# A change to a kernel

A Trainium2 kernel in Tile. Each change is traced through the code before it is run; then its result is given, and at the end why.

## The inputs

From the reference program:

~~~python
D_MODEL = 1024
BATCH = 1
SEQ = 1024
DEPTH = 1
D_MIX = D_MODEL
D_MLSTM = D_MIX // 2
D_SSM = D_MIX - D_MLSTM
MLSTM_HEADS = 4
MLSTM_DV = D_MLSTM // MLSTM_HEADS
MLSTM_DQK = MLSTM_DV // 2
MLSTM_CHUNK = 128
QK_CONV = 5
SSM_GROUP = 16
SSM_GROUPS = D_SSM // SSM_GROUP
SSM_STATE = 64
D_FF = 2816
N_SUB = 3
DEEP_ALPHA = (2.0 * DEPTH) ** 0.25
DEEP_BETA = (8.0 * DEPTH) ** -0.25
LN_EPS = 1e-5
F_BIAS_LO = 3.0
F_BIAS_HI = 6.0
LOG_STEP_MIN = math.log(1e-3)
LOG_STEP_MAX = math.log(1e-1)
Q_COLS = MLSTM_HEADS * MLSTM_DQK
K_COLS = MLSTM_HEADS * MLSTM_DQK
V_COLS = D_MLSTM
O_COLS = D_MLSTM
IG_COLS = 2 * MLSTM_HEADS
FG_COLS = 2 * MLSTM_HEADS
U_COLS = D_SSM
SPLIT_POINTS = (Q_COLS, Q_COLS + K_COLS, Q_COLS + K_COLS + V_COLS,
                Q_COLS + K_COLS + V_COLS + O_COLS,
                Q_COLS + K_COLS + V_COLS + O_COLS + IG_COLS,
                Q_COLS + K_COLS + V_COLS + O_COLS + IG_COLS + FG_COLS)
_first_inputs = setup_inputs
~~~

The reference program's inputs, by name, type and shape:

~~~text
x: float32 [1, 1024, 1024]
c: float32 [1, 1024]
w_ada: float32 [1, 1024, 9216]
b_ada: float32 [1, 9216]
ffn1_w_up: float32 [1, 1024, 5632]
ffn1_w_down: float32 [1, 2816, 1024]
ln1_g: float32 [1, 1024]
ln1_b: float32 [1, 1024]
w_in: float32 [1, 1024, 2064]
b_in: float32 [1, 2064]
qk_conv_w: float32 [1, 5, 512]
qk_conv_b: float32 [1, 512]
mlstm_norm_g: float32 [1, 512]
ssm_lam_re: float32 [1, 2, 32, 64]
ssm_lam_im: float32 [1, 2, 32, 64]
ssm_log_step: float32 [1, 2, 32]
ssm_b_re: float32 [1, 32, 64, 16]
ssm_b_im: float32 [1, 32, 64, 16]
ssm_c_re: float32 [1, 2, 32, 16, 64]
ssm_c_im: float32 [1, 2, 32, 16, 64]
ssm_d: float32 [1, 512]
ssm_glu_w: float32 [1, 512, 512]
ssm_glu_b: float32 [1, 512]
ssm_norm_g: float32 [1, 512]
w_out: float32 [1, 1024, 1024]
ln2_g: float32 [1, 1024]
ln2_b: float32 [1, 1024]
ffn2_w_up: float32 [1, 1024, 5632]
ffn2_w_down: float32 [1, 2816, 1024]
ln3_g: float32 [1, 1024]
ln3_b: float32 [1, 1024]
~~~

## The kernel

This version passes the check below. Parts that the changes do not touch are left out, as marked.

~~~python
import math
from contextlib import ExitStack
import concourse.bass as bass
import concourse.tile as tile
from concourse import mybir
F32 = mybir.dt.float32
F32R = mybir.dt.float32r
I32 = mybir.dt.int32
AF = mybir.ActivationFunctionType
OP = mybir.AluOpType
AX = mybir.AxisListType
PSUM = bass.MemoryType.PSUM
DRAM = bass.MemoryType.DRAM
D = 1024
S = 1024
# ... lines 16 to 31 left out
def mm3(nc, out, ah, al, bh, bl, first, last, more=False):
# ... lines 33 to 188 left out
class Stream:
# ... lines 190 to 194 left out
    def add(self, src, n, uses=1):
# ... lines 196 to 207 left out
        K, V = self.K, self.K.nc.any
# ... lines 209 to 230 left out
    def add_left(self, a11, a12, a21, a22, p, kept, hold):
        src = {"a11": a11, "a12": a12, "a21": a21, "a22": a22}
        names = {5: ("a21", "a22"), 6: ("a11",), 3: ("a12",), 1: (), 7: ("a21",), 2: ("a12",), 4: ("a22",)}[p]
        load = () if hold and p in (7, 2, 4) else names
        def fn(c):
            V, r = self.K.nc.any, dict(zip(load, self.raws.pop(c)))
# ... lines 237 to 259 left out
        self.chunks.append((tuple(src[n] for n in load), 512, fn))
# ... lines 261 to 270 left out
    def load(self, lim):
        while self.nl <= min(lim, len(self.chunks) - 1):
            srcs, n, _ = self.chunks[self.nl]
            if self.nl > self.ns and self.K.slots + len(srcs) > NSLOT - 1:
                break
            rs = []
            for src in srcs:
                r = self.K.S()
                self.K.nc.sync.dma_start(r[:, :n], src)
                rs.append(r)
            self.raws[self.nl] = rs
            self.nl += 1
    def ensure(self, c):
        while self.ns <= min(c + AHEAD_SPLIT, len(self.chunks) - 1):
            if self.ns > c and self.K.slots + SPARE > NSLOT:
                break
            self.load(self.ns)
            self.chunks[self.ns][2](self.ns)
            self.ns += 1
        self.load(c + AHEAD_SPLIT + AHEAD_LOAD)
# ... lines 291 to 309 left out
class Kern:
    def __init__(self, ctx, tc, I, O, phases=("ffn1", "mixer", "ffn2")):
        self.tc, self.nc, self.I, self.O, self.phases = tc, Clock(self, tc.nc), I, O, phases
        self.slots, self.tight, self.empty = 0, False, [0.0] * NSLOT
        ctx.enter_context(tc.manual_schedule())
        per = ctx.enter_context(tc.tile_pool(name="per", bufs=1))
        self.sb = ctx.enter_context(tc.tile_pool(name="sb", bufs=1))
        self.ps = ctx.enter_context(tc.tile_pool(name="ps", bufs=1, space=PSUM))
        dr = ctx.enter_context(tc.tile_pool(name="dram", bufs=1, space=DRAM))
# ... lines 319 to 323 left out
        self.R = [[None, None] for _ in range(KD)]
        self.Mh = [[None, None] for _ in range(KD)]
        self.Ml = [[None, None] for _ in range(KD)]
        self.ident = per.tile([128, 128], F32, name="ident")
        self.meanw = per.tile([128, 128], F32, name="meanw")
        self.one = per.tile([128, 1], F32, name="one")
        self.vec = per.tile([128, sum(w for _, w in VECS)], F32, name="vec")
# ... lines 331 to 343 left out
        self.Wd = dr.tile([8, 2, 128, 512], F32, name="Wd")
# ... lines 345 to 355 left out
    def S(self, shape=(128, 512), dt=F32):
        t = self.sb.tile(list(shape), dt, name="s", tag="s", bufs=NSLOT)
        return Ref(t, Slot(self, t.tensor.name))
# ... lines 359 to 363 left out
    def bank(self, hold=False):
# ... lines 365 to 416 left out
    def refill(self, lane):
        nc = self.nc
        for _ in range(8):
# ... lines 420 to 462 left out
    def settle(self, lane):
        for b in [b for b, hold in lane.banks.items() if not hold and b in self.live]:
            if not any(b in op.r or b in op.w for op in lane.q if not callable(op)):
                self.give(b)
                del lane.banks[b]
# ... lines 468 to 483 left out
    def run_jobs(self):
        jobs, st = self.jobs, self.st
        np_ = 0
        for i, j in enumerate(jobs):
# ... lines 488 to 496 left out
            for _ in j.run():
                self.pump()
    def consts(self):
        nc, I = self.nc, self.I
# ... lines 501 to 514 left out
    def ada(self, js):
        nc = self.nc
        todo = [(j, y) for j in js for y in range(2)]
        def load(j, y):
            return [self.ada_load(j, 4 * y + x) for x in range(4)]
        nxt = load(*todo[0])
# ... lines 521 to 529 left out
        for i, (j, y) in enumerate(todo):
            w, nxt = nxt, load(*todo[i + 1]) if i + 1 < len(todo) else None
            yield
            pb = self.bank()
            for x in range(4):
                for kc in range(KD):
                    c = slice(kc % 4 * 32, kc % 4 * 32 + 32)
                    nc.tensor.matmul(pb[c, x * 128:x * 128 + 128], self.cpad[:, kc, :], w[x][kc // 4][:, kc % 4, :],
                                     start=x == 0 and kc < 4, stop=x == 3 and kc >= 4)
            del w
# ... lines 540 to 547 left out
            del acc
# ... lines 549 to 557 left out
        V = self.nc.vector
        s1 = self.Gp[sub]
        V.tensor_scalar(s1, self.mod(sub, 1), 1.0, None, op0=OP.add)
        V.tensor_tensor(self.Bp[sub], s1, self.v[b], op=OP.mult)
        V.tensor_tensor(self.Bp[sub], self.Bp[sub], self.mod(sub, 0), op=OP.add)
        V.tensor_tensor(s1, s1, self.v[g], op=OP.mult)
# ... lines 564 to 568 left out
    def rsqrt(self, y, v, t):
        V = self.nc.vector
        V.tensor_scalar(y.bitcast(I32), v.bitcast(I32), -0.5, 1597463007.0, op0=OP.mult, op1=OP.add)
        for _ in range(3):
# ... lines 573 to 575 left out
    def ln(self, h, g, b, sub, flag):
        nc = self.nc
        V, A, n = nc.vector, nc.any, HT
# ... lines 579 to 591 left out
        V.tensor_tensor(s0, s0, s1, op=OP.add)
        nc.tensor.matmul(pm, self.meanw, s0, start=True, stop=True)
        del s0, s1
# ... lines 595 to 612 left out
        del q, x, sq
# ... lines 614 to 621 left out
        for k in range(KD):
# ... lines 623 to 626 left out
            del m
# ... lines 628 to 638 left out
    def up_jobs(self, w_up, f0, n, sub, skip=0, afirst=0, drains=((), ()), halves=(0, 1)):
# ... lines 640 to 646 left out
        def job(i, u, h, cs):
            def run():
                pt = self.bank()
                ws = [st.get(c) for c in cs]
                for k in range(KD):
                    wh, wl = ws[k // 4]
                    c = slice((k % 4) * 128, (k % 4 + 1) * 128)
# ... lines 654 to 682 left out
    def hidden(self, sub, f, h, x):
        nc, V = self.nc, self.nc.any
# ... lines 685 to 698 left out
        t1, t2, t4 = (self.S() for _ in range(3))
        V.tensor_tensor(t1, b12, b11, op=OP.subtract)
        put(5, t1)
        V.tensor_tensor(t2, b22, t1, op=OP.subtract)
        put(6, t2)
        V.tensor_tensor(b12, b22, b12, op=OP.subtract)
        put(7, b12)
        V.tensor_tensor(t4, b21, t2, op=OP.subtract)
        put(4, t4)
    def tokens_mix(self, sub):
        nc = self.nc
        V = nc.any
        yield from self.wait(("m", sub, 0), ("m", sub, 1))
        T = self.T = [[None] * 4 for _ in range(4)]
# ... lines 713 to 726 left out
    def pair_jobs(self, w_up, f, sub):
        nc, st = self.nc, self.st
        V = nc.vector
# ... lines 730 to 733 left out
        bank = {}
# ... lines 735 to 767 left out
        def job(p):
            def run():
# ... lines 770 to 776 left out
                for k in range(4):
                    c = slice(k * 128, (k + 1) * 128)
                    rh, rl = right(p, k)
                    mm3(nc, b, wh[:, c], wl[:, c], rh, rl, p in opens and k == 0, k == 3, p not in opens)
                    if f == NF - 1:
                        del rh, rl
# ... lines 783 to 792 left out
    def down_jobs(self, w, rows, x, sub, passes, drain=(), after=None, fetch=None):
# ... lines 794 to 807 left out
        for pi, units in enumerate(passes):
            banks = {}
            new, last = halves([units]) - halves(passes[:pi]), halves([units]) - halves(passes[pi + 1:])
            ys = sorted({k // 4 for k, _ in units})
            for i, kt in enumerate(rows):
# ... lines 813 to 817 left out
                def run(i=i, units=units, banks=banks, ys=ys, last=last, pi=pi):
# ... lines 819 to 825 left out
                    for un in units:
                        k, hh = un
                        wh, wl = ws[k // 4]
                        cc = slice(k % 4 * 128, k % 4 * 128 + 128)
                        mm3(nc, banks[un], wh[:, cc], wl[:, cc], *hsp[i, hh], i == 0, i == n - 1)
                        yield
                    for hh in last:
                        del hsp[i, hh]
# ... lines 834 to 868 left out
    def drop_m(self):
        self.Mh, self.Ml = ([[None, None] for _ in range(KD)] for _ in range(2))
# ... lines 871 to 878 left out
    def product_jobs(self, w, n, sub, src, post):
        nc, st = self.nc, self.st
        V = nc.vector
        kept = [{} for _ in range(n)]
# ... lines 883 to 906 left out
        def job(p, i, wc, tc, banks):
            def run():
                if i == 0:
                    self.room(4)
                    banks.extend(self.bank() for _ in range(4))
# ... lines 912 to 917 left out
                for m in range(4):
                    cc = slice(m * 128, m * 128 + 128)
# ... lines 920 to 939 left out
    def add_to(self, sub, k, h, x, cs=slice(0, HT)):
# ... lines 941 to 960 left out
    def end_jobs(self, w, rows, sub):
        nc, st = self.nc, self.st
        hc, wc = {}, {}
        def load(i, h):
            hc[i, h] = st.add(self.Hd[i][:, h * HT:(h + 1) * HT], 512, 4)
            if h == 0:
                for y in range(2):
                    wc[i, y] = st.add_gated(w[i * 128:(i + 1) * 128, 512 * y:512 * y + 512], y, S // 128)
            return len(st.chunks) - 1
        for t in range(S // 128):
            h, ts = self.tok(t)
            if t % 4 == 0:
                last = {i: load(i, h) for i in rows}
            banks = []
            for i in rows:
                def run(t=t, h=h, ts=ts, i=i, banks=banks):
                    if i == rows[0]:
                        n = 2 if t == S // 128 - 1 else 4
                        self.room(n)
                        banks.extend(self.bank() for _ in range(n))
# ... lines 981 to 995 left out
    def end_ln(self, t, banks):
        nc = self.nc
        V = nc.vector
# ... lines 999 to 1001 left out
        xs = [self.S() for _ in range(2)]
# ... lines 1003 to 1030 left out
    def start_jobs(self):
# ... lines 1032 to 1034 left out
        def job(k):
            def run():
# ... lines 1037 to 1043 left out
                del self.x0[k, 0], self.x0[k, 1]
# ... lines 1045 to 1054 left out
    def start_loads(self):
        nc, I = self.nc, self.I
        for k in range(KD):
            self.ld[1, k] = self.ada_load(1, k)
            self.mark(("ld", 1, k))
            x = self.xs[k] = [self.S() for _ in range(2)]
# ... lines 1061 to 1065 left out
            del x, r
# ... lines 1067 to 1071 left out
    def start_mods(self):
        nc = self.nc
        V = nc.vector
# ... lines 1075 to 1077 left out
        todo = [(1, [k]) for k in range(KD)] + [(0, list(range(KD))[slice(*x)]) for x in START_G]
        for j, ks in todo:
# ... lines 1080 to 1082 left out
            if n == 1:
# ... lines 1084 to 1095 left out
                del x
            else:
                pa = self.bank()
                for x, k in enumerate(ks):
                    w = self.ld.pop((j, k))
                    for kc in range(KD):
                        c = slice(kc % 4 * 32, kc % 4 * 32 + 32)
# ... lines 1103 to 1114 left out
            del w, acc
# ... lines 1116 to 1125 left out
    def start_w(self):
        nc = self.nc
        for k in range(KD):
# ... lines 1129 to 1133 left out
            del r, wh, wl
            self.mark(("w", k))
            yield
    def start_m(self):
        nc = self.nc
        pb = None
        for h in range(2):
            for k in range(KD):
                yield from self.wait(("g", 0, k), ("s", k))
                if h == 0:
# ... lines 1144 to 1147 left out
                    del r
# ... lines 1149 to 1158 left out
                del x
# ... lines 1160 to 1170 left out
    def s5_gen(self):
        nc, I = self.nc, self.I
        V, P = nc.vector, nc.gpsimd
        G = 32
        pk = [self.S([128, 16, G]) for _ in range(2)]
# ... lines 1176 to 1180 left out
        def load_bc(q):
            bc = self.S([128, 4, 8, 16])
            gs = slice(q * 8, (q + 1) * 8)
            for d in range(2):
                for c, n in enumerate(("b_re", "b_im")):
                    nc.sync.dma_start(bc[d * 64:(d + 1) * 64, c], I[n][:, gs])
            for c, n in enumerate(("c_re", "c_im")):
                nc.sync.dma_start(bc[:, 2 + c], I[n][:, gs])
# ... lines 1189 to 1211 left out
        V.tensor_tensor(lrs, lr, step, op=OP.mult)
        exp(mag, lrs)
        yield
        V.tensor_tensor(a0, li, step, op=OP.mult)
# ... lines 1216 to 1219 left out
        r2, b0, b1 = t(), t(), t()
        bi = t().bitcast(I32)
        V.tensor_scalar(bi, a1.bitcast(I32), 1, None, op0=OP.bitwise_and)
        V.tensor_copy(b0, bi)
        V.tensor_scalar(bi, a1.bitcast(I32), 2, None, op0=OP.bitwise_and)
        V.tensor_copy(b1, bi)
        V.tensor_scalar(b1, b1, -1.0, 1.0, op0=OP.mult, op1=OP.add)
        yield
        V.tensor_tensor(r2, a0, a0, op=OP.mult)
        V.tensor_scalar(a2, r2, 1.0 / 362880.0, -1.0 / 5040.0, op0=OP.mult, op1=OP.add)
        for c in (1.0 / 120.0, -1.0 / 6.0):
            V.tensor_tensor(a2, a2, r2, op=OP.mult)
            V.tensor_scalar(a2, a2, c, None, op0=OP.add)
        V.tensor_tensor(a2, a2, r2, op=OP.mult)
        V.tensor_tensor(a2, a2, a0, op=OP.mult)
        V.tensor_tensor(a2, a2, a0, op=OP.add)
        V.tensor_scalar(a3, r2, -1.0 / 3628800.0, 1.0 / 40320.0, op0=OP.mult, op1=OP.add)
        for c in (-1.0 / 720.0, 1.0 / 24.0, -0.5, 1.0):
            V.tensor_tensor(a3, a3, r2, op=OP.mult)
            V.tensor_scalar(a3, a3, c, None, op0=OP.add)
        yield
        V.tensor_tensor(a1, a3, a2, op=OP.subtract)
        V.tensor_tensor(a1, a1, b0, op=OP.mult)
        V.tensor_tensor(sn, a2, a1, op=OP.add)
        V.tensor_tensor(sn, sn, b1, op=OP.mult)
        V.tensor_tensor(cs, a3, a1, op=OP.subtract)
        V.tensor_scalar(b0, b0, -2.0, 1.0, op0=OP.mult, op1=OP.add)
        V.tensor_tensor(b1, b1, b0, op=OP.mult)
        V.tensor_tensor(cs, cs, b1, op=OP.mult)
        yield
        abr, abi, cfr, cfi = t(), t(), t(), t()
        V.tensor_tensor(abr, mag, cs, op=OP.mult)
        V.tensor_tensor(abi, mag, sn, op=OP.mult)
        V.tensor_scalar(a0, abr, -1.0, None, op0=OP.add)
        V.tensor_tensor(a1, lr, lr, op=OP.mult)
        V.tensor_tensor(a2, li, li, op=OP.mult)
        V.tensor_tensor(a1, a1, a2, op=OP.add)
        V.reciprocal(a3, a1)
        V.tensor_tensor(a1, a0, lr, op=OP.mult)
        V.tensor_tensor(a2, abi, li, op=OP.mult)
        V.tensor_tensor(a1, a1, a2, op=OP.add)
        V.tensor_tensor(cfr, a1, a3, op=OP.mult)
        V.tensor_tensor(a1, abi, lr, op=OP.mult)
        V.tensor_tensor(a2, a0, li, op=OP.mult)
        V.tensor_tensor(a1, a1, a2, op=OP.subtract)
        V.tensor_tensor(cfi, a1, a3, op=OP.mult)
        yield
        def cmul(orr, oi, xr, xi, yr, yi, p, q):
            V.tensor_tensor(p, xr, yr, op=OP.mult)
            V.tensor_tensor(q, xi, yi, op=OP.mult)
            V.tensor_tensor(orr, p, q, op=OP.subtract)
            V.tensor_tensor(p, xr, yi, op=OP.mult)
            V.tensor_tensor(q, xi, yr, op=OP.mult)
            V.tensor_tensor(oi, p, q, op=OP.add)
        u = self.S([128, 7, 2, G])
        ur, ui = u[:, 0, 0], u[:, 0, 1]
        b2, b3 = t(), t()
        def renorm(xr, xi):
            V.tensor_tensor(a0, xr, xr, op=OP.mult)
            V.tensor_tensor(a1, xi, xi, op=OP.mult)
            V.tensor_tensor(a0, a0, a1, op=OP.add)
            V.tensor_scalar(a0, a0, -0.5, 1.5, op0=OP.mult, op1=OP.add)
            V.tensor_tensor(xr, xr, a0, op=OP.mult)
            V.tensor_tensor(xi, xi, a0, op=OP.mult)
        renorm(cs, sn)
        cmul(b2, b3, cs, sn, cs, sn, a0, a1)
        renorm(b2, b3)
        yield
        cmul(cs, sn, b2, b3, b2, b3, a0, a1)
        renorm(cs, sn)
        cmul(ur, ui, cs, sn, cs, sn, a0, a1)
        renorm(ur, ui)
        yield
        V.tensor_tensor(a0, mag, mag, op=OP.mult)
        V.tensor_tensor(a0, a0, a0, op=OP.mult)
        V.tensor_tensor(self.r8, a0, a0, op=OP.mult)
        cfur, cfui = t(), t()
        V.tensor_tensor(a0, cfr, ur, op=OP.mult)
        V.tensor_tensor(a1, cfi, ui, op=OP.mult)
        V.tensor_tensor(cfur, a0, a1, op=OP.add)
# ... lines 1300 to 1306 stand in the diff
            renorm(u[:, i, 0], u[:, i, 1])
            yield
        pn = [self.S([128, 10, G]) for _ in range(2)]
        V.memset(pn[0][:, 0], 1.0)
        V.memset(pn[1][:, 0], 0.0)
        V.tensor_copy(pn[0][:, 1], abr)
        V.tensor_copy(pn[1][:, 1], abi)
        for j in range(2, 10):
            x, y = j // 2, j - j // 2
            cmul(pn[0][:, j], pn[1][:, j], pn[0][:, x], pn[1][:, x], pn[0][:, y], pn[1][:, y], a0, a1)
            if j % 2:
                yield
        pw = [self.S([128, G, 10]) for _ in range(2)]
        pv_ = self.S([128, 2, G, 8])
        pv = [pv_[:, c] for c in range(2)]
        for c in range(2):
            V.tensor_copy(pw[c][0:64], pn[c][0:64].rearrange("p j g -> p g j"))
            V.tensor_copy(pw[c][64:128], pn[c][64:128, 9::-1].rearrange("p j g -> p g j"))
            V.tensor_copy(pv[c][0:64], pn[c][0:64, 0:8].rearrange("p j g -> p g j"))
            V.tensor_copy(pv[c][64:128], pn[c][64:128, 7::-1].rearrange("p j g -> p g j"))
            yield
        del pn
        if S5_LATE:
            yield from self.wait(("down", 0))
        for q in range(4):
            bc = bcn if q else load_bc(0)
            if q < 3:
                bcn = load_bc(q + 1)
            qs = slice(q * 8, (q + 1) * 8)
            br, bi_, cr, ci = (bc[:, i] for i in range(4))
            cz = self.S([128, 2, 8, 32])
            cz = [cz[:, c] for c in range(2)]
            cb = [x.rearrange("p (a b) (c h) -> p a b c h", b=2, c=2) for x in cz]
            cv = self.S([128, 4, 8, 16])
            t1, t2, cv = cv[:, 2], cv[:, 3], [cv[:, c] for c in range(2)]
            for x in cb:
                P.memset(x[:, :, 0, 1], 0.0)
                P.memset(x[:, :, 1, 0], 0.0)
            for out, fr, fi in ((cv, cfur, cfui), (None, cfr, cfi)):
                fr = fr[:, qs].unsqueeze(2).to_broadcast([128, 8, 16])
                fi = fi[:, qs].unsqueeze(2).to_broadcast([128, 8, 16])
                if out:
                    cmul(*out, br, bi_, fr, fi, t1, t2)
                else:
                    for o, x, y, op in ((0, fr, fi, OP.subtract), (1, fi, fr, OP.add)):
                        V.tensor_tensor(t1, br, x, op=OP.mult)
                        V.tensor_tensor(t2, bi_, y, op=OP.mult)
                        p1, p2 = (t.rearrange("p (a b) h -> p a b h", b=2) for t in (t1, t2))
                        for e in range(2):
                            V.tensor_tensor(cb[o][:, :, e, e], p1[:, :, e], p2[:, :, e], op=op)
                yield
            pks = [self.bank(True), self.bank(True)]
            for b4 in range(2):
                b = 2 * q + b4
                ws = []
                for b2_ in range(2):
                    bt = 2 * b + b2_
                    gs = slice(2 * bt, 2 * bt + 2)
                    ls_ = slice(4 * b4 + 2 * b2_, 4 * b4 + 2 * b2_ + 2)
                    w = [self.S([128, 2, 10, 16]) for _ in range(2)]
                    t1, t2 = self.S([128, 2, 10, 16]), self.S([128, 2, 10, 16])
                    def bcs(x):
                        return x[:, ls_].unsqueeze(2).to_broadcast([128, 2, 10, 16])
                    def bcj(x):
                        return x[:, gs].unsqueeze(3).to_broadcast([128, 2, 10, 16])
                    P.tensor_tensor(t2, bcs(ci), bcj(pw[1]), op=OP.mult)
                    V.tensor_tensor(t1, bcs(cr), bcj(pw[0]), op=OP.mult)
                    yield
                    V.tensor_tensor(w[0], t1, t2, op=OP.subtract)
                    P.tensor_tensor(t2, bcs(ci), bcj(pw[0]), op=OP.mult)
                    yield
                    V.tensor_tensor(t1, bcs(cr), bcj(pw[1]), op=OP.mult)
                    yield
                    V.scalar_tensor_tensor(w[1], t1, -1.0, t2, op0=OP.mult, op1=OP.subtract)
                    yield
                    for c in range(2):
                        nc.sync.dma_start(
                            self.Wd[b, c, :, b2_ * 256:(b2_ + 1) * 256].rearrange("p (g x) -> p g x", g=2),
                            w[c][:, :, 1:9, :].rearrange("p g j h -> p g (j h)"))
                    ws.append(w)
                    del t1, t2, w
                    yield
                for c in range(2):
                    for gi in range(2):
                        for b2_ in range(2):
                            co = slice(32 * (2 * b4 + b2_), 32 * (2 * b4 + b2_) + 32)
                            for d in range(2):
                                l = slice(d * 64, d * 64 + 64)
# ... lines 1395 to 1398 left out
                del ws
                yield
                gs = slice(4 * b, 4 * b + 4)
                ls_ = slice(4 * b4, 4 * b4 + 4)
                def vb(x):
                    return x[:, ls_].unsqueeze(2).to_broadcast([128, 4, 8, 16])
                def vj(x):
                    return x[:, gs].unsqueeze(3).to_broadcast([128, 4, 8, 16])
                for c in range(2):
                    t1, t2 = self.S([128, 4, 8, 16]), self.S([128, 4, 8, 16])
                    P.tensor_tensor(t2, vb(cv[1]), vj(pv[1 - c]), op=OP.mult)
# ... lines 1410 to 1421 left out
                    del t1, t2, vt
# ... lines 1423 to 1436 left out
        eb = [self.S([128, G, 16]) for _ in range(2)]
# ... lines 1438 to 1448 left out
        for b in range(8):
            gs = slice(4 * b, 4 * b + 4)
            def A(c):
                return ea[:, c, gs].unsqueeze(3).to_broadcast([128, 4, 8, 16])
            def B(c):
                return eb[c][:, gs].unsqueeze(2).to_broadcast([128, 4, 8, 16])
            for c in range(2):
                t1, t2 = self.S([128, 4, 8, 16]), self.S([128, 4, 8, 16])
                P.tensor_tensor(t2, A(1), B(1 - c), op=OP.mult)
# ... lines 1458 to 1463 left out
                del t1, t2
    def bc_ap(self, t, off, ap):
        return bass.AP(tensor=t.tensor, offset=t.offset + off, ap=ap)
    def in_jobs(self, drains):
        nc, I, st = self.nc, self.I, self.st
        V, P = nc.vector, nc.gpsimd
# ... lines 1470 to 1475 left out
        def f_out(i, h, pt):
# ... lines 1477 to 1491 left out
            else:
                if h == 0:
                    x = cur[i] = [self.S([128, 516]) for _ in range(2)]
                    P.memset(x[0][:, 0:2], 0.0)
                    P.memset(x[1][:, 514:516], 0.0)
# ... lines 1497 to 1503 left out
        def f_job(i, h, cs):
            def run():
                pt = self.bank()
                ws = [st.get(c) for c in cs]
                for k in range(KD):
                    wh, wl = ws[k // 4]
                    c = slice((k % 4) * 128, (k % 4 + 1) * 128)
# ... lines 1511 to 1517 left out
        def t_job(wi, h, k, c, banks):
            def run():
                if k == 0:
# ... lines 1521 to 1524 left out
                    banks.extend(self.bank() for _ in range(4))
                wh, wl = st.get(c)
                for t in range(4):
                    ts = slice(t * 128, (t + 1) * 128)
                    mm3(nc, banks[t], self.Mh[k][h][:, ts], self.Ml[k][h][:, ts], wh, wl, k == 0, k == KD - 1)
                if k == KD - 1:
                    for t in range(4):
                        if wi == 0:
                            x = self.S([128, 4, 129])
                            P.memset(x[:, :, 128:129], 1.0)
# ... lines 1535 to 1541 left out
                    if h:
                        del bvo[wi]
# ... lines 1544 to 1554 left out
        for n, (what, h) in enumerate(IN_ORDER):
# ... lines 1556 to 1568 left out
            if h not in [x for _, x in IN_ORDER[n + 1:]]:
                self.jobs.append(Job(-1, drop(h)))
    def conv(self, x, i):
        V = self.nc.vector
# ... lines 1573 to 1586 left out
    def gates(self):
        nc = self.nc
        V = nc.vector
        NR = 36
        RW = (slice(0, 4), slice(32, 36))
# ... lines 1592 to 1595 left out
        es = [self.S()[64:100] for _ in range(2)]
# ... lines 1597 to 1607 left out
        del es, gf, f, x
        yield
        gb = [self.S([NR, 512]) for _ in range(2)]
        gm = [self.S([NR, 512]) for _ in range(2)]
# ... lines 1612 to 1617 left out
        def sl(d, c):
            lo = (c % 4) * 128
            return slice(lo, lo + 128) if d == 0 else slice(lo + 127, lo - 1 if lo else None, -1)
# ... lines 1621 to 1626 left out
        del lf
        for h in range(2):
            for r in RW:
                V.tensor_tensor(gi[h][r], gi[h][r], gb[h][r], op=OP.subtract)
        yield
        for j in range(8):
            for d in range(2):
                r = RW[d]
                c = j if d == 0 else 7 - j
                h, s = c // 4, sl(d, c)
                le = (c % 4) * 128 + (127 if d == 0 else 0)
                V.tensor_tensor_scan(gm[h][r, s], gi[h][r, s], gi[h][r, s], mm[r, c:c + 1], op0=OP.max, op1=OP.max)
                V.tensor_copy(me[r, c:c + 1], gm[h][r, le:le + 1])
                cn = c + 1 if d == 0 else c - 1
                if 0 <= cn < 8:
                    V.tensor_tensor(mm[r, cn:cn + 1], gb[h][r, le:le + 1], me[r, c:c + 1], op=OP.add)
            yield
        for d in range(2):
            for h in range(2):
                nc.sync.dma_start(self.Mr[d, :, h * 512:(h + 1) * 512], gm[h][RW[d]])
        V.tensor_tensor(dc, mm, me, op=OP.subtract)
        nc.scalar.activation(dc, dc, AF.Exp)
        for d in range(2):
            nc.sync.dma_start(self.Dc[d], dc[RW[d]])
        for hh in range(2):
            nc.sync.dma_start(self.dec[hh * 64:(hh + 1) * 64].rearrange("p d a c -> p (d a) c"),
                              self.bc_ap(self.Dc, hh * 8, [[0, 64], [16, 4], [1, 8]]))
        yield
        def ch(x):
            return x.rearrange("p (c t) -> p c t", c=4)
        def cols_of(x, q, h):
            pb = self.bank()
            for c in range(4):
                nc.tensor.transpose(pb[:, c * NR:(c + 1) * NR], x[:, c * 128:(c + 1) * 128], self.ident[:NR, :NR])
            pv = pb[:, :4 * NR].rearrange("p (c r) -> p c r", c=4)
            for d in range(2):
                nc.scalar.activation(self.gcols[:, 4 * h:4 * h + 4, q, d, :], pv[:, :, 32 * d:32 * d + 4], AF.Copy)
        for h in range(2):
            cs = slice(4 * h, 4 * h + 4)
            cols_of(gi[h], 0, h)
            x = self.S([NR, 512])
            V.memset(x, 0.0)
            for r in RW:
                V.tensor_tensor(ch(x)[r], mm[r, cs].unsqueeze(2).to_broadcast([4, 4, 128]), ch(gm[h])[r],
                                op=OP.subtract)
            yield
            nc.scalar.activation(x, x, AF.Exp)
            for d in range(2):
                nc.sync.dma_start(self.Wr[d, :, h * 512:(h + 1) * 512], x[RW[d]])
            del x
            for r in RW:
                V.tensor_tensor(gb[h][r], gb[h][r], gm[h][r], op=OP.add)
                V.tensor_tensor(ch(gi[h])[r], ch(gi[h])[r], me[r, cs].unsqueeze(2).to_broadcast([4, 4, 128]),
                                op=OP.subtract)
            yield
            y = self.S([NR, 512])
            V.memset(y, 0.0)
            for r in RW:
                nc.scalar.activation(y[r], gb[h][r], AF.Exp, scale=-1.0)
            yield
            cols_of(y, 2, h)
            del y
            nc.scalar.activation(gi[h], gi[h], AF.Exp)
            yield
            cols_of(gi[h], 3, h)
            yield
    def s5_mix(self, par):
        nc = self.nc
        V, P, A = nc.vector, nc.gpsimd, nc.any
        def gx(x):
            return x.rearrange("p (g c) -> p g c", g=4)
        def load(src):
            t = self.S()
            nc.sync.dma_start(t, src)
            return t
        def loads(b):
            ct, g4 = b // 2, 4 * (b % 2)
            u = self.S([128, 4, 128])
            nc.sync.dma_start(u, self.Ud[ct].rearrange("j h g c -> (j h) g c")[:, g4:g4 + 4, :])
            v = [load(self.Vd[b, c]) for c in range(2)]
            e = [load(self.Ed[b, c]) for c in range(2)]
# ... lines 1708 to 1724 stand in the diff
        u, v, e = nxt
        z = zmm(u, v)
        v = nxt = None
        for b in range(par, 8, 2):
# ... lines 1729 to 1736 stand in the diff
            V.tensor_tensor(t[1], ei, z[1], op=OP.mult)
            yield
            A.tensor_tensor(t[0], t[0], t[1], op=OP.add)
            V.tensor_tensor(t[2], er, z[1], op=OP.mult)
            V.tensor_tensor(t[3], ei, z[0], op=OP.mult)
            self.free(*z)
            yield
            A.tensor_tensor(t[2], t[2], t[3], op=OP.subtract)
            yield
# ... lines 1746 to 1759 stand in the diff
            del zs, zc, x, rt, rf, s
            t = [self.S() for _ in range(4)]
            if b < 6:
                yield from self.wait(("u", b // 2 + 1))
                nxt = loads(b + 2)
            A.tensor_tensor(t[0], ei, si, op=OP.mult)
            A.tensor_tensor(t[1], er, sr, op=OP.mult)
            yield
            A.tensor_tensor(t[0], t[1], t[0], op=OP.subtract)
            A.tensor_tensor(t[2], er, si, op=OP.mult)
            A.tensor_tensor(t[3], ei, sr, op=OP.mult)
            yield
            A.tensor_tensor(t[2], t[2], t[3], op=OP.add)
            del si, sr, e, er, ei
            yield
            yb = self.bank()
# ... lines 1776 to 1789 stand in the diff
            v = nxt = None
            yield
    def glu(self):
        nc, I = self.nc, self.I
        V, P = nc.vector, nc.gpsimd
        gbn = self.v["glu_bn"]
        gbh = self.small("gbh", [128, 4], 1)
        V.tensor_scalar(gbh, gbn[:, :4], 0.5, None, op0=OP.mult)
        y = {}
        for k in range(4):
            yield from self.wait(("y", 2 * k), ("y", 2 * k + 1))
            for h in range(2):
                t = y[k, h] = self.S()
                nc.sync.dma_start(t.rearrange("p (t c) -> p t c", t=4),
                                  self.Yd[k, 4 * h:4 * h + 4].rearrange("t h g c -> (h g) t c"))
            yield
        gw = []
        for k in range(4):
            gw.append(self.S())
            nc.sync.dma_start(gw[k], I["glu_w"][:, k])
        for k in range(4):
            for h in range(2):
                nc.scalar.activation(y[k, h], y[k, h], AF.Gelu_apprx_tanh)
        for k in range(4):
            self.mixed[4 + k] = [self.S() for _ in range(2)]
        yield
        for k in range(4):
            gw[k] = self.st.split(gw[k])
            yield
        for h in range(2):
            y2, acc, ys = [], None, []
            for k in range(4):
                ys.append(self.st.split(y[k, h]))
            yield
            for co in range(4):
                pb = self.bank()
                cc = slice(co * 128, (co + 1) * 128)
                for k in range(4):
                    mm3(nc, pb, gw[k][0][:, cc], gw[k][1][:, cc], *ys[k], k == 0, k == 3)
                if co == 3:
                    del ys
                    if h:
                        del gw
                t = self.S()
                nc.scalar.activation(t, pb, AF.Tanh, scale=0.5, bias=gbh[:, co:co + 1])
                V.scalar_tensor_tensor(t, t, 1.0, y[co, h], op0=OP.add, op1=OP.mult)
                y2.append(t)
                sq = self.S()
                nc.scalar.activation(sq, t, AF.Square)
                if co == 0:
                    acc = sq
                else:
                    nc.any.tensor_tensor(acc, acc, sq, op=OP.add)
                del t, sq
                yield
            pv = self.bank()
            for t in range(4):
                self.colsum(pv[:, t:t + 1], acc[:, t * 128:(t + 1) * 128], self.meanw[:, :1])
            del acc
            for k in range(4):
                del y[k, h]
            v = self.small("gv", [128, 3, 4])
            V.tensor_scalar(v[:, 0], pv[:, :4], D / 512.0, 4.0 * EPS, op0=OP.mult, op1=OP.add)
            self.rsqrt(v[:, 1], v[:, 0], v[:, 2])
            yield
            pr = self.bank(True)
            for t in range(4):
                nc.tensor.transpose(pr[:, t * 128:(t + 1) * 128], v[:, 1, t:t + 1].to_broadcast([128, 128]), self.ident)
            prv = pr.rearrange("p (t c) -> p t c", t=4)
            for co in range(4):
                for x in range(2):
                    o = self.mixed[4 + co][x].rearrange("p (c t) -> p t c", t=8)[:, 4 * h:4 * h + 4, :]
                    cc = slice(64 * x, 64 * x + 64)
                    V.scalar_tensor_tensor(o, y2[co].rearrange("p (t c) -> p t c", t=4)[:, :, cc],
                                           gbn[:, 4 + co:5 + co], prv[:, :, cc], op0=OP.mult, op1=OP.mult)
                yield
            self.free(pr)
    def tok(self, c):
        return c // 4, slice((c % 4) * 128, (c % 4 + 1) * 128)
    def mlstm(self):
        nc = self.nc
        V, P = nc.vector, nc.gpsimd
# ... lines 1872 to 1876 left out
        for d in range(2):
            P.affine_select(mk[:, d], mk[:, d], pattern=[[1, 128]] if d == 0 else [[-1, 128]], compare_op=OP.is_ge,
                            fill=1e30, base=0, channel_multiplier=-1 if d == 0 else 1)
        self.PT, self.KT, self.cell, self.first, self.over = {}, {}, {}, set(), 0
        for h in range(4):
            self.mixed[h] = [self.S() for _ in range(2)]
# ... lines 1883 to 1893 left out
        for j, cs in enumerate(pairs):
# ... lines 1895 to 1900 left out
            for x, c in enumerate(cs):
                hc, ts = self.tok(c)
                mrs = ms[x]
                for d in range(2):
                    P.tensor_tensor(mrs[d], mrs[d], mk[:, d].unsqueeze(1).to_broadcast([128, 4, 128]), op=OP.add)
# ... lines 1906 to 1910 left out
                for a in range(2):
                    for p in range(2):
                        l = slice(p * 64, p * 64 + 64)
# ... lines 1914 to 1924 left out
                del mrs
                ms[x] = None
                yield
            del kt
    def direction(self, d):
        nc = self.nc
        V, P = nc.vector, nc.gpsimd
# ... lines 1932 to 1934 left out
        for j in range(8):
            c = j if d == 0 else 7 - j
            hc, ts = self.tok(c)
            if j in (1, 4):
# ... lines 1939 to 1943 left out
                del x
# ... lines 1945 to 1953 left out
            for a in range(2):
                for p in range(2):
                    if j:
                        l = slice(p * 64, p * 64 + 64)
# ... lines 1958 to 1992 left out
            del v, KT, PT
            if second:
                del self.v1[c], self.KT[c]
# ... lines 1996 to 2002 left out
        V = nc.vector
# ... lines 2004 to 2008 left out
        V.scalar_tensor_tensor(x, o, 1.0, x, op0=OP.add, op1=OP.mult)
# ... lines 2010 to 2031 left out
        nc, I = self.nc, self.I
# ... lines 2033 to 2043 left out
        nc, I = self.nc, self.I
# ... lines 2045 to 2079 left out
def pack(inp):
# ... lines 2081 to 2124 left out
    a["vecs"] = np.concatenate([vec[n] for n, _ in VECS], 1)
# ... lines 2126 to 2135 left out
    I = {k[3:]: nc.dram_tensor(k, list(v.shape), mybir.dt.from_np(v.dtype), kind="ExternalInput").ap()
         for k, v in arrays.items()}
# ... lines 2138 to 2142 left out
~~~

## The check

Each version is built for the chip and then run in the instruction-level simulator with its race detector on. The run must end, and the outputs must be finite and agree with the reference within bounds. A version can fail by a data race, a semaphore race, a deadlock, NaN or inf, wrong values, a read of memory that it has not written, or a refusal by the build. The simulator fills memory that was never written with NaN and refuses most reads of bytes that still belong to an earlier tile. Tile gives a tile its slot at its first write; tiles of one tag take their slots in the order in which the code first writes them, while other ready work may be reordered; a deadlock over slots is found when the kernel is built.

## Change 1, to the kernel above

~~~diff
--- before.py
+++ after.py
@@ -1300,7 +1300,6 @@
         V.tensor_tensor(a0, cfi, ur, op=OP.mult)
         V.tensor_tensor(a1, cfr, ui, op=OP.mult)
         V.tensor_tensor(cfui, a0, a1, op=OP.subtract)
-        V.tensor_scalar(ui[64:128], ui[64:128], -1.0, None, op0=OP.mult)
         yield
         for i in range(1, 7):
             cmul(u[:, i, 0], u[:, i, 1], u[:, i - 1, 0], u[:, i - 1, 1], u[:, i - 1, 0], u[:, i - 1, 1], a0, a1)
@@ -1708,17 +1707,23 @@
             return u, v, e
         def loads2(b):
             ct, g4 = b // 2, 4 * (b % 2)
-            w = [load(self.Wd[b, c]) for c in range(2)]
+            for c in range(2):
+                for d in range(2):
+                    l = slice(64 * d, 64 * d + 64)
+                    nc.sync.dma_start(w[c][d][l], self.Wd[b, c][l])
             mt = self.S([128, 4, 128])
             nc.sync.dma_start(mt, self.Md[ct].rearrange("j h g x -> (j h) g x")[:, g4:g4 + 4, :])
-            return w, mt
+            return mt
         def zmm(u, v):
             z = [self.bank(True), self.bank(True)]
             for g in range(4):
                 for c in range(2):
-                    nc.tensor.matmul(z[c][:, g * 128:(g + 1) * 128], v[c][:, g * 128:(g + 1) * 128], u[:, g, :],
-                                     start=True, stop=True)
+                    for d in range(2):
+                        l = g * 128 + 64 * d
+                        nc.tensor.matmul(z[c][64 * d:64 * d + 64, g * 128:(g + 1) * 128], v[c][:, l:l + 64],
+                                         u[:, g, ::-1] if d else u[:, g, :], start=True, stop=True)
             return z
+        w = None
         yield from self.wait(("u", 0), ("tables",))
         nxt = loads(par)
         yield
@@ -1729,8 +1734,7 @@
             er, ei = e
             rt = self.S([128, 4, 128])
             nc.scalar.activation(rt, self.r8[:, 4 * b:4 * b + 4].unsqueeze(2).to_broadcast([128, 4, 128]), AF.Copy)
-            P.memset(rt[0:64, :, 0:1], 0.0)
-            P.memset(rt[64:128, :, 127:128], 0.0)
+            P.memset(rt[:, :, 0:1], 0.0)
             rf = rt.rearrange("p g c -> p (g c)")
             t = [self.S() for _ in range(4)]
             V.tensor_tensor(t[0], er, z[0], op=OP.mult)
@@ -1746,14 +1750,16 @@
             zs = t[2], t[0]
             del t
             s = []
-            w, mt = loads2(b)
+            if b == par:
+                w = [[self.S(), self.S()] for _ in range(2)]
+                for c in range(2):
+                    for d in range(2):
+                        P.memset(w[c][d][64 - 64 * d:128 - 64 * d], 0.0)
+            mt = loads2(b)
             for zc in zs:
                 x = self.S([128, 514])
-                V.tensor_tensor_scan(x[0:64, 2:514], rf[0:64], zc[0:64], 0.0, op0=OP.mult, op1=OP.add)
-                V.tensor_tensor_scan(x[64:128, 511::-1], rf[64:128, ::-1], zc[64:128, ::-1],
-                                     0.0, op0=OP.mult, op1=OP.add)
-                P.memset(x[0:64, 1:386:128], 0.0)
-                P.memset(x[64:128, 128:513:128], 0.0)
+                V.tensor_tensor_scan(x[:, 2:514], rf, zc, 0.0, op0=OP.mult, op1=OP.add)
+                P.memset(x[:, 1:386:128], 0.0)
                 s.append(x[:, 1:513])
                 yield
             si, sr = s
@@ -1776,14 +1782,17 @@
             for g in range(4):
                 gs = slice(g * 128, (g + 1) * 128)
                 nc.tensor.matmul(yb[:, gs], mt[:, g, :], u[:, g, :], start=True, stop=False)
-                nc.tensor.matmul(yb[:, gs], w[0][:, gs], t[0][:, gs], start=False, stop=False)
-                nc.tensor.matmul(yb[:, gs], w[1][:, gs], t[2][:, gs], start=False, stop=True)
+                for c in range(2):
+                    x = gx(t[2 * c])[:, g]
+                    for d in range(2):
+                        nc.tensor.matmul(yb[:, gs], w[c][d][:, gs], x[:, ::-1] if d else x, start=False, stop=c + d == 2)
+            del x
             y = self.S([128, 4, 128])
             nc.scalar.activation(y, gx(yb), AF.Copy)
             ct, g4 = b // 2, 4 * (b % 2)
             nc.sync.dma_start(self.Yd[ct].rearrange("t h g c -> (t h) g c")[:, g4:g4 + 4, :], y)
             self.mark(("y", b))
-            del t, w, mt, y
+            del t, mt, y
             if b < 6:
                 u, v, e = nxt
                 z = zmm(u, v)
~~~

### Trace

1. The hunks in order.
- H1 (`s5_gen`): removes the negation of `ui[64:128]`, i.e. `u[64:128, 0, 1]`, the seed of the squaring loop over `u[:, 1..6]`.
- H2 (`loads2`): `Wd[b, c]` is loaded in two 64-partition halves into four tiles `w[c][d]` instead of two full tiles; `w` is no longer returned.
- H3 (`zmm`): each matmul into banks `z[c]` splits into two of M=64, output partitions `64*d`, with `u` reversed for d=1; `w = None` is added.
- H4: two memsets on `rt` become one at column 0 on 128 partitions.
- H5: four tag-"s" tiles are allocated at `b == par` with half memsets; one scan and one memset over 128 partitions replace the split pair.
- H6: the `yb` group has 5 matmuls per g instead of 3, reversed `x` for d=1, `stop=c + d == 2`; `del x` is added and `w` is no longer deleted.

2. The old convention for partitions 64:128. Chunk c is the column inside a group of 128.
- The forward half computes `zs = conj(E)·z`: real `er*z0 + ei*z1`, imaginary `er*z1 - ei*z0`. It scans with real `r8`, then multiplies by E. With E[c] = u^c, s'[c] = u^-c·s[c] turns s[c] = r8·u·s[c-1] + z[c] into a real recurrence.
- The old backward half ran c descending, so it needed E[c] = u^-c, which the negated `ui[64:128]` gave.
- In the new code column c' = 127 - c holds chunk c, the scan ascends in c', and the recurrence has the forward form. E[c'] = u^c' is then needed, and removing the negation supplies it.
- `cfur` and `cfui` are computed before the removed line, so they used the un-negated `u` before and still do. Their factor conj(u) offsets the one-column shift: output column c' multiplies E[c'] by state c'-1, one power of u too many, on both halves now. In the old backward half, E[c]·s'[c+1] = u^-c·u^(c+1)·s carried the same extra u, so the same factor holds.
- The lines that build `ea`, `eb` and write `Ed` are left out. The printed `A(c)` and `B(c)` show no split by half.

3. H3 by hand.
- `v[c]` is [128, 512], columns (g, state p). For g=0: d=0 takes columns 0:64 to partitions 0:64, d=1 takes 64:128 to partitions 64:128. For g=3, d=1: l = 448, columns 448:512, output columns 384:512. These are the same state-to-partition positions as before, in bounds.
- Does `start=True` spoil a neighbour? The Trainium skill, "PSUM — Partial Sum Buffer", says the flag clears written-bits, not data, in the bank on the quadrants written. Every `z` matmul overwrites and none accumulates, so all 128×512 elements hold their value.
- The two writes are different column tiles of one row tile (K=128). The same page allows column tiles to share a bank on disjoint partitions; its warning concerns row tiles. Start partition 64 is a legal tile position.
- The reversed operand is the moving one, with step -1 inside the 128 columns of `u[:, g]`. The Trainium skill does not say whether a moving operand may step backwards. Nothing printed refuses it, but no printed line settles it either, so this stays open as a build risk.

4. H4 and the scan in H5.
- `rf` is zero at flat columns 0, 128, 256, 384, so each group restarts on all partitions, matching the ascending order.
- The scan writes `x[:, 2:514]`, 512 columns: x[2+i] = state i. `s = x[:, 1:513]` gives s[j] = x[1+j] = state j-1.
- `x[:, 1:386:128]` covers columns 1, 129, 257, 385, which are s[0], s[128], s[256], s[384]. Column 1 is written only by this memset, now on all 128 partitions. Column 0 is never read. No unwritten byte enters `s`.
- The memset overlaps the scan output at 129, 257, 385. That is a write after write on one tile, which Tile orders in code order. The scan's SBUF inputs `rf` and `zc` both start at partition 0.

5. Who writes `w[c][d]`?
- For d=0 the memset covers `[64:128]` and the DMA `[0:64]`. For d=1 the memset covers `[0:64]` and the DMA `[64:128]`. Each tile is fully written before the first `yb` matmul.
- `loads2` reads `w` as a closure variable of `s5_mix`. It is assigned at `b == par`, just before the first call. Each parity's generator has its own `w`.
- Trips for par=0 are b = 0, 2, 4, 6. At b=2 the DMA rewrites the live half of tiles that b=0's matmuls read. Tile tracks this write after read on the tile. The zero halves are untouched through b=6.
- `Wd[b, c][l]` is [64, 512] fp32 to [64, 512] fp32, a plain copy legal on the sync queue.

6. H6 by hand for one g.
- The matmuls are `mt` (start), then (c,d) = (0,0), (0,1), (1,0), (1,1). `stop` is true only at (1,1), the last.
- `t[2*c]` gives `t[0]` and `t[2]`, as before.
- (c,0) contracts only partitions 0:64 in forward order. (c,1) contracts only 64:128, with output column n reading `x[:, 127-n]`, which is chunk n's incoming backward state. The zero halves multiply finite, written data, so they add 0 and not NaN.
- The start at g+1 clears bits of the whole bank after group g is complete. The skill's "TensorE: Matmul & The Clock Gate" states that matmuls start and end in program order, so no open group is cut.
- `del x`: `x` was deleted earlier in `del zs, zc, x, rt, rf, s`, rebound in the g loop and deleted again, so the name exists and the view releases `t`.

7. Slots of tag "s".
- Before, each generator held 2 `w` slots from `loads2` to the end of a trip. Now it holds 4 from the first trip until the generator ends. That is +2 at the peak and +4 between trips, per parity.
- `NSLOT` and the `Slot` accounting are left out, so the total cannot be formed. `Stream.load` and `ensure` throttle on `self.K.slots`, which absorbs some growth.
- The four tiles are first written by memsets in allocation order, before `mt`.
- No waits or marks are removed. `("y", b)` is still set each trip. PSUM bank use is unchanged.

8. Weighing. No printed line yields a certain fault. The sign removal matches the reversed column order, and coverage and accumulation flags close. Two possibilities remain open: a build refusal of the backward moving operand, then slot exhaustion. The riskiest new data access is the matmul read of the persistent `w[c][d]`, closed by `P.memset(w[c][d][64 - 64 * d:128 - 64 * d], 0.0)` together with the half DMA. The version is expected to pass.

Verdict before the run: it passes the check (chance of passing: 66 in 100).

### Result

The version passed the check. It also gave the right result on a Trainium2 chip.

## Why change 1 passed

A near version failed with a data race:

~~~text
PsumBankConflict: PSUM bank conflict (core 0): PE WRITE(b_10056) and the earlier PE WRITE(b_10056) both use PSUM bank 6, partitions 0-31, and nothing orders them: the earlier instruction is PE instruction #4886 and engine PE is only synchronized with PE instructions through #4866. PSUM collision: two Tensor Engine matmuls from different row tiles (stationary operands at SBUF partitions 0 and 64, tiling mode 64x128) write the same PSUM bank quadrant (partitions 0-127 and 0-127) without ordering. The PE array runs different row tiles of one tiling mode concurrently; on trn2 this is NRT error 1004 (PSUM_COLLISION) at 4 or more fp32 columns per matmul and silently wrong sums at 1-2 columns.
[cut]
~~~

From that version to this one (the hunks that bear on the fault; 2 others are left out):

~~~diff
--- before.py
+++ after.py
@@ -1708,8 +1708,11 @@
         def loads2(b):
             ct, g4 = b // 2, 4 * (b % 2)
-            w = [load(self.Wd[b, c]) for c in range(2)]
+            for c in range(2):
+                for d in range(2):
+                    l = slice(64 * d, 64 * d + 64)
+                    nc.sync.dma_start(w[c][d][l], self.Wd[b, c][l])
             mt = self.S([128, 4, 128])
             nc.sync.dma_start(mt, self.Md[ct].rearrange("j h g x -> (j h) g x")[:, g4:g4 + 4, :])
-            return w, mt
+            return mt
         def zmm(u, v):
             z = [self.bank(True), self.bank(True)]
@@ -1747,5 +1751,10 @@
             del t
             s = []
-            w, mt = loads2(b)
+            if b == par:
+                w = [[self.S(), self.S()] for _ in range(2)]
+                for c in range(2):
+                    for d in range(2):
+                        P.memset(w[c][d][64 - 64 * d:128 - 64 * d], 0.0)
+            mt = loads2(b)
             for zc in zs:
                 x = self.S([128, 514])
@@ -1772,12 +1781,10 @@
             yb = self.bank()
             for g in range(4):
-                nc.tensor.matmul(yb[:, g * 128:(g + 1) * 128], mt[:, g, :], u[:, g, :], start=g == 0, stop=False)
-            for c in range(2):
-                for d in range(2):
-                    l = slice(64 * d, 64 * d + 64)
-                    for g in range(4):
-                        gs = slice(g * 128, (g + 1) * 128)
-                        x = gx(t[2 * c])[l, g]
-                        nc.tensor.matmul(yb[:, gs], w[c][l, gs], x[:, ::-1] if d else x, start=False, stop=c + d == 2)
+                gs = slice(g * 128, (g + 1) * 128)
+                nc.tensor.matmul(yb[:, gs], mt[:, g, :], u[:, g, :], start=True, stop=False)
+                for c in range(2):
+                    x = gx(t[2 * c])[:, g]
+                    for d in range(2):
+                        nc.tensor.matmul(yb[:, gs], w[c][d][:, gs], x[:, ::-1] if d else x, start=False, stop=c + d == 2)
             del x
             y = self.S([128, 4, 128])
~~~

The likeliest break was the `yb` group, where the backward half needs a reversed moving operand and so its own matmul.

The near version cut both operands at `l = slice(64 * d, 64 * d + 64)`. `w[c][l, gs]` starts at partition 0 or 64 with K=64, and both write `yb[:, gs]` on all 128 partitions. The message reports this: "stationary operands at SBUF partitions 0 and 64, tiling mode 64x128", one bank, unordered. It names the tile only as `b_10056`; of the matmuls in the diff, only the near version's `w[c][l, gs]` ones have K=64 and write 128 partitions, and they write `yb`. The rule is in the message and in the Trainium skill, "PSUM — Partial Sum Buffer": different row tiles may not write one bank at once. The two agree.

This version uses `w[c][d][:, gs]` and `gx(t[2 * c])[:, g]`. All 5 matmuls per g have K=128 from partition 0, so they are one row tile. `P.memset(w[c][d][64 - 64 * d:128 - 64 * d], 0.0)` zeroes the half the DMA leaves, so each matmul adds only its own direction.

The blamed lines are not in the kernel before the change, whose `w[0][:, gs]` was full-K. The split in `zmm` stands in both versions; it makes column tiles on disjoint partitions, which that page allows.

The trace in hindsight. The forecast was right. Steps 5 and 6 carried it: `w[c][d]` fully written, zero halves adding 0. The trace applied the row-tile rule only to `zmm` (step 3) and never to `yb`; step 6 cited program order instead, which does not cover different row tiles. Step 2 rested on the left-out `ea`, `eb` and `Ed` lines, step 7 on the left-out `NSLOT`. The pass and the chip run settle both open doubts: the step -1 moving operand builds and gives right values, and the four held slots per parity fit.

To carry over. When a change splits an accumulating matmul by partition halves, check the start partition and K of each stationary operand: different row tiles of one tiling mode writing one PSUM bank quadrant unordered collide. Full-K operands with a zeroed half stay in one row tile, provided every partition of them is written.
